# A change to a kernel

A Trainium2 kernel in raw Bass. Each change is traced through the code before it is run; then its result is given, and at the end why.

## The inputs

From the reference program:

~~~python
D_MODEL = 1024
BATCH = 1
SEQ = 512
DEPTH = 1
MIX_WIDTH = D_MODEL
MOBA_WIDTH = MIX_WIDTH // 2
MOBA_HEAD_DIM = 64
MOBA_HEADS = MOBA_WIDTH // MOBA_HEAD_DIM
MOBA_BLOCK = 256
MOBA_TOPK = 3
QUERY_CHUNK = 128
GDN_WIDTH = MIX_WIDTH - MOBA_WIDTH
GDN_HEAD_DIM = 128
GDN_HEADS = GDN_WIDTH // GDN_HEAD_DIM
GDN_CONV = 4
GDN_CHUNK = 64
IN_SPLITS = (MOBA_WIDTH,) * 4 + (GDN_WIDTH,) * 4 + (GDN_HEADS, GDN_HEADS)
IN_WIDTH = sum(IN_SPLITS)
RMS_EPS = 1e-6
NEG_INF = -1e30
CHUNK = 64
EPS = 1e-6
LRU_WIDTH = D_MODEL
LRU_HEADS = 8
LRU_HEAD_DIM = LRU_WIDTH // LRU_HEADS
LRU_CONV = 4
LRU_C = 8.0
CONV_WIDTH = D_MODEL
CONV_GROUPS = 8
CONV_K = 3
N_BRANCHES = 2
IN_COLS = 2 * LRU_WIDTH + 3 * CONV_WIDTH + N_BRANCHES * D_MODEL
PEER_HEADS = 8
PEER_NKEYS = 128
PEER_N = PEER_NKEYS * PEER_NKEYS
PEER_DKEY = 256
PEER_HALF = PEER_DKEY // 2
PEER_TOPK = 16
PEER_BLOCK = 128
_drawn_inputs = setup_inputs
def setup_inputs(seed=0):
    out = dict(first_inputs(seed))
    for name, value in second_inputs(seed + 1).items():
        if name != "x":
            out[name + "_2"] = value
    return out
def setup_inputs(seed=0):
    import zlib
    import numpy as np
    out = dict(_drawn_inputs(seed))
    spreads = {}
    factors = {'norm1_g_2': 2.831,
     'conv_a_b_2': 15.427,
     'b_a_2': 64.0,
     'b_x_2': 64.0,
     'norm2_g_2': 26.392,
     'final_g_2': 8.077}
    for name, (base, spread) in spreads.items():
        noise = np.random.default_rng([zlib.crc32(name.encode()), seed]).standard_normal(out[name].shape)
        drawn = base * np.exp(spread * noise) if base else spread * noise
        out[name] = __import__('jax').numpy.asarray(drawn.astype(out[name].dtype))
    for name, factor in factors.items():
        out[name] = (out[name] * factor).astype(out[name].dtype)
    return out
~~~

## The kernel

This version passes the check below. Parts that the changes do not touch are left out, as marked.

~~~python
from contextlib import ExitStack
import concourse.bass as bass
from concourse import mybir
F32 = mybir.dt.float32
F32R = mybir.dt.float32r
BF16 = mybir.dt.bfloat16
U32 = mybir.dt.uint32
ALU = mybir.AluOpType
ACT = mybir.ActivationFunctionType
AX_X = mybir.AxisListType.X
P = 128
T = 512
TT = T // P
D = 1024
DC = D // P
# ... lines 16 to 20 left out
PROJ = 32
Z_FROM = 24
G_HEADS = 4
G_CONV = 4
BA = 2 * G_HEADS
LEVELS = 7
SEC = 256
L_HEADS = 8
PEER_HEADS, NKEYS, TOPK = 8, 128, 16
EXPERT_TILES = NKEYS
# ... lines 31 to 35 left out
COLS, _at = {}, 0
for _name, _n in (("norm_pre", 8), ("norm1", 8), ("norm2", 8), ("conv", 48), ("conv_a", 32),
                  ("conv_a_b", 8), ("b_a", 8), ("b_x", 8), ("conv_b", 24), ("lam", 8)):
    COLS[_name] = (_at, _n)
    _at += _n
NCOLS = _at
COLS_A = COLS["conv_a"][0]
class Chain:
    def __init__(self, eng, sem, i=None, per=0, done=0):
        self.eng, self.sem, self.i, self.per, self.n, self.done = eng, sem, i, per, 0, done
    def value(self):
        return self.done + self.n if self.i is None else self.i * self.per + (self.done + self.n)
    def add(self, ins):
        self.n += 1
        ins.then_inc(self.sem, 1)
    def wait(self):
        self.eng.wait_ge(self.sem, self.value())
# ... lines 53 to 55 left out
    def end(self):
        assert self.i is None or self.n == self.per, (self.n, self.per)
def after(count):
    return count + 1
class Kit:
    def __init__(self, nc, ctx):
        self.nc, self.ctx, self.used = nc, ctx, []
    def sb(self, name, shape, dt=F32, ctx=None, side=None):
        return (ctx or self.ctx).enter_context(self.nc.sbuf_tensor(name, shape, dt, side=side))
    def sem(self, name):
        self.used.append(self.nc.alloc_semaphore(name=name))
        return self.used[-1]
    def credit(self):
# ... lines 69 to 75 stand in the diff
        self.used = []
    def sems(self, name, n):
        return [self.sem(f"{name}{i}") for i in range(n)]
def refined_rsqrt(chain, dve, out, root, square_sum, tmp, scale):
    chain(dve.tensor_scalar(square_sum, square_sum, scale, EPS, ALU.mult, ALU.add))
    chain(dve.reciprocal(out, root))
# ... lines 82 to 85 left out
class NormAndTurn:
    def __init__(self, nc, k, tag, out, weight, xs, stat, rooted=False):
        self.k, self.out, self.w0, self.xs, self.stat, self.rooted = k, out, COLS[weight][0], xs, stat, rooted
        self.vec, self.sq, self.root, self.scaled, self.turned, self.his, self.los = (
            k.sem(f"{tag}_{n}") for n in ("vec", "sq", "root", "scaled", "turned", "hi", "lo"))
    def squares(self, act, x_in=None):
        k, stat = self.k, self.stat
        for t in range(TT):
            if x_in is not None:
# ... lines 95 to 97 left out
        act.activation(stat[:, TT:2 * TT], stat[:, 0:TT], ACT.Sqrt, scale=1.0 / D, bias=k.eps[:, 0:1]).then_inc(self.root, 1)
    def highs(self, act):
        k = self.k
        for c in range(DC):
            act.wait_ge(self.turned, c + 1)
            act.activation(self.out[0][:, c, :], k.ps[c][:, :], ACT.Copy, scale=k.cols[:, self.w0 + c:self.w0 + c + 1]
                           ).then_inc(self.his, 1)
    def scale(self, dve):
# ... lines 106 to 113 left out
    def lows(self, dve):
        k = self.k
        hi, lo = self.out
        for c in range(DC):
            dve.wait_ge(self.his, c + 1)
            dve.scalar_tensor_tensor(out=lo[:, c, :], in0=k.ps[c][:, :], scalar=k.cols[:, self.w0 + c:self.w0 + c + 1],
                                     in1=hi[:, c, :].bitcast(F32), op0=ALU.mult, op1=ALU.subtract).then_inc(self.los, 1)
# ... lines 121 to 128 left out
    def low_ready(self, pe, c):
        pe.wait_ge(self.los, c + 1)
def project_first(nc, k, io, src, w8, proj, gates, z_raw):
    hi, lo = src
    beta, g = gates
    w_dram = io["w_in"][0].rearrange("(c p) n -> p c n", p=P)
    w0, n_ch = COLS["conv"][0], 3 * G_HEADS
    per, sections = SEC // P, 2
    step = per * sections
    steps = Z_FROM // step
    pairs, unit_pairs = n_ch // 2, G_HEADS
    with ExitStack() as st:
        raw = [k.sb(f"p_raw{b}", [P, DC, SEC], ctx=st) for b in range(sections)]
        whi = [k.sb(f"p_whi{b}", [P, DC, SEC], F32R, ctx=st) for b in range(sections)]
        wlo = [k.sb(f"p_wlo{b}", [P, DC, SEC], F32R, ctx=st) for b in range(sections)]
        w8h, w8l = (k.sb(f"p_w8{n}", [P, DC, BA], F32R, ctx=st) for n in "hl")
        ba_t = k.sb("p_ba_t", [BA, T], ctx=st)
        ba = k.sb("p_ba", [P, TT, BA], ctx=st)
        bias = k.sb("p_bias", [P, 2, G_HEADS], ctx=st)
        z = k.sb("p_z", [P, 3, TT, G_HEADS], ctx=st)
        acc, sq, root = ([k.sb(f"p_{n}{b}", [P, T], ctx=st) for b in range(2)] for n in ("acc", "sq", "root"))
        raw_in, w_hi, w_lo = (k.sems(f"p_{n}", sections) for n in ("raw_in", "w_hi", "w_lo"))
        product, kept = k.sems("p_product", step), k.sems("p_kept", step)
        acc_done, silu_done, squared, summed, rooted, unit = (
            k.sems(f"p_{n}", 2) for n in ("acc_done", "silu_done", "squared", "summed", "rooted", "unit"))
        vec, w8_split, w8_product, ba_kept, bias_in, z_made, z_act, decay_rate, gates_done, masks = (
            k.sem(f"p_{n}") for n in ("vec", "w8_split", "w8_product", "ba_kept", "bias_in", "z_made", "z_act",
                                      "decay_rate", "gates_done", "masks"))
        chunk = lambda i: (i * step + DQ0) % DZ0
        def steps_of(eng, body):
            body(0, False, False, False)
            body(1, True, True, False)
            with eng.Fori(2, steps - 1) as i:
# ... lines 162 to 165 left out
        rows = [k.sb(f"rows{n}", [P, P], ctx=st) for n in range(2)]
        n_first = COLS_A
# ... lines 168 to 175 stand in the diff
            @block.sync
            def _(sp):
                def load(i, b):
                    sp.dma_start(raw[b][:, :, :], w_dram[:, :, bass.ds(chunk(i) * P + b * SEC, SEC)]).then_inc(raw_in[b], 16)
                for t in range(TT):
# ... lines 181 to 186 stand in the diff
                    for b in range(sections):
                        sp.wait_ge(w_lo[b], after(i))
                        load(i, b)
                for b in range(2):
                    sp.dma_start(z_raw[b][:, :, :], w_dram[:, :, (Z0 + b) * P:(Z0 + b + 1) * P]).then_inc(z_in[b], 16)
            @block.gpsimd
            def _(pool):
                pool.memset(k.ident[:, :], 0.0).then_inc(ident_zero, 1)
# ... lines 195 to 200 stand in the diff
                order(pool.memset(k.upto[:, :], 1.0))
                order(pool.affine_select(out=k.upto[:, :], in_=k.upto[:, :], compare_op=ALU.is_ge, fill=0.0,
# ... lines 203 to 212 left out
                        order(pool.affine_select(out=m, in_=m, compare_op=ALU.is_ge, fill=0.0, base=base,
                                                 pattern=[[steps[0], n], [steps[1], 2 * half]], channel_multiplier=cm))
# ... lines 215 to 233 stand in the diff
                        mm = pe.transpose(k.ps[5][:, t * BA:(t + 1) * BA], ba_t[:, t * P:(t + 1) * P], k.ident[0:BA, 0:BA])
# ... lines 235 to 240 stand in the diff
                        pe.wait_ge(kept[n], after(i))
                        for c in range(DC):
                            for w, x in ((whi, hi), (whi, lo), (wlo, hi)):
# ... lines 244 to 250 stand in the diff
                                pe.wait_ge(ba_kept, after(2))
                                pe.wait_ge(squared[h], after(i - 1))
# ... lines 253 to 255 left out
            @block.scalar
            def _(act):
# ... lines 258 to 293 stand in the diff
                        act.activation(proj[:, i * 2 + (DQ0 + h - 2), :], acc[h][:, :], ACT.Silu).then_inc(silu_done[h], 1)
                def body(i, convolved, square, scaled):
                    for n in range(step):
                        act.wait_ge(product[n], after(i + 1))
# ... lines 298 to 306 stand in the diff
                                act.wait_ge(summed[h], after(i - 1))
                                act.wait_ge(unit[h], after(i * 2 - 4))
                                act.activation(root[h][:, :], k.ps[4 + h][:, :], ACT.Sqrt, bias=k.eps[:, 0:1]).then_inc(rooted[h], 1)
# ... lines 310 to 318 left out
            def _(dve):
                dve.memset(k.eps[:, :], EPS).then_inc(values_set, 1)
                dve.memset(k.ones[:, :], 1.0).then_inc(values_set, 1)
                for n, scale in ((0, P ** -0.5), (1, 1.0)):
                    dve.memset(k.qk_scale[:, 2 * n:2 * n + 2], scale).then_inc(values_set, 1)
                dve.wait_ge(values_set, 4)
                dve.wait_ge(rows_turned, 2)
                dve.tensor_copy(k.cols[:, 0:n_first], k.ps[6][:, 0:n_first]).then_inc(cols_done, 1)
                dve.tensor_copy(k.cols[:, n_first:NCOLS], k.ps[7][:, 0:n_rest]).then_inc(cols_done, 1)
                def low(i, b):
                    dve.wait_ge(w_hi[b], after(i + 1))
                    dve.tensor_tensor(wlo[b][:, :, :], raw[b][:, :, :], whi[b][:, :, :].bitcast(F32),
                                      ALU.subtract).then_inc(w_lo[b], 1)
# ... lines 332 to 347 left out
                def body(i, convolved, square, scaled):
                    low(i, 1)
                    if convolved:
                        for n in range(step):
# ... lines 352 to 359 stand in the diff
                            dve.wait_ge(rooted[h], after(i - 1))
                            y = proj[:, i * 2 + (DQ0 + h - 4), :]
# ... lines 362 to 364 left out
                                                     op0=ALU.mult, op1=ALU.mult).then_inc(unit[h], 1)
                dve.wait_ge(cols_done, 2)
# ... lines 367 to 379 stand in the diff
                        dve.wait_ge(bias_in, after(32))
                    dve.tensor_tensor(z[:, 0, t, :], ba[:, t, G_HEADS:BA], bias[:, 1, :], ALU.add).then_inc(z_made, 1)
                order = Chain(dve, gates_done, done=1)
                dve.wait_ge(decay_rate, after(1))
                dve.wait_ge(z_act, after(3))
                order(dve.tensor_scalar(z[:, 0, :, :], z[:, 0, :, :], 0.0, None, ALU.max))
                order(dve.tensor_tensor(z[:, 0, :, :], z[:, 0, :, :], z[:, 2, :, :], ALU.add))
# ... lines 387 to 393 stand in the diff
                body(steps - 1, True, True, True)
def attention(nc, k, io, xt, raw, proj, mixed):
    hi, lo = xt
    w_dram = io["w_in"][0].rearrange("(c p) n -> p c n", p=P)
# ... lines 398 to 400 left out
    with ExitStack() as st:
        whi, wlo = ([k.sb(f"a_{n}{b}", [P, DC, P], F32R, ctx=st) for b in range(2)] for n in ("whi", "wlo"))
        raw_in, w_hi, w_lo = (k.sems(f"a_{n}", 2) for n in ("raw_in", "w_hi", "w_lo"))
        z_product, z_kept = k.sem("a_z_product"), k.sem("a_z_kept")
# ... lines 405 to 413 left out
        steps = [(p, b, qt) for p in range(2) for qt in range(TT) for b in range(2)]
# ... lines 415 to 418 left out
        dist_made, v_turned, v_kept, slopes_made = (k.sem(f"a_{n}") for n in ("dist_made", "v_turned", "v_kept", "slopes_made"))
        pair_ready, scored, logits_made, max_neg, exped, turned, kept_t, weighted, normed, vec = (
            k.sem(f"a_{n}") for n in ("pair_ready", "scored", "logits_made", "max_neg", "exped", "turned", "kept_t",
                                      "weighted", "normed", "vec"))
        k.credit()
        with nc.Block() as block:
            @block.sync
            def _(sp):
                for j, c in enumerate(z_chunks):
                    if j < 2:
                        continue
                    sp.wait_ge(w_lo[j % 2], after(j // 2))
                    sp.dma_start(raw[j % 2][:, :, :], w_dram[:, :, c * P:(c + 1) * P]).then_inc(raw_in[j % 2], 16)
# ... lines 432 to 439 left out
            def _(pe):
# ... lines 441 to 468 left out
                def project(i, n, part):
# ... lines 470 to 476 left out
                    at = (r - 1) * 8 + part * 4
# ... lines 478 to 496 left out
            def _(dve):
# ... lines 498 to 512 left out
                def low(j):
                    dve.wait_ge(w_hi[j % 2], after(j // 2 + 1))
                    dve.tensor_tensor(wlo[j % 2][:, :, :], raw[j % 2][:, :, :], whi[j % 2][:, :, :].bitcast(F32), ALU.subtract
                                      ).then_inc(w_lo[j % 2], 1)
# ... lines 517 to 542 left out
            def _(act):
# ... lines 544 to 548 left out
                def high(j):
                    if j >= 2:
                        act.wait_ge(raw_in[j % 2], after(j // 2 * 16))
                        act.wait_ge(z_product, after(j - 1))
                    act.activation(whi[j % 2][:, :, :], raw[j % 2][:, :, :], ACT.Copy).then_inc(w_hi[j % 2], 1)
# ... lines 554 to 573 left out
def delta_prepare(nc, k, qkv, gates, kept):
    beta, g = gates
    H = G_HEADS
    heads = lambda ap: ap.rearrange("p (h n) -> p h n", h=H)
    with ExitStack() as st:
        two = lambda name: [k.sb(f"d_{name}{a}", [P, H, P], ctx=st) for a in range(2)]
        qst, kst, vst, dec, at, m, mt, x, tmp = (two(n) for n in ("q", "k", "v", "dec", "at", "m", "mt", "x", "tmp"))
# ... lines 581 to 589 left out
        with nc.Block() as block:
# ... lines 591 to 656 left out
            def _(act):
                with act.Fori(0, TT // 2) as i:
# ... lines 659 to 667 left out
                    for a in range(2):
# ... lines 669 to 672 left out
                        for h in range(H):
                            act.activation(kept["kdec"][:, c, h, :], b3[:, h, :], ACT.Copy,
                                           scale=small[a][:, 3, h:h + 1]).then_inc(s["k_kept"][a], 1)
# ... lines 676 to 680 left out
                    for lv in range(1, LEVELS):
                        for a in range(2):
                            act.wait_ge(s["x_ready"][a], after(i * last + lv))
                            act.activation(x[a][:, :, :], heads(k.ps[4 * a][:, :]), ACT.Copy).then_inc(s["x_kept"][a], 1)
# ... lines 685 to 741 left out
def delta_scan(nc, k, gates, kept, qkv, o):
    beta, _ = gates
    H = G_HEADS
    heads = lambda ap: ap.rearrange("p (h n) -> p h n", h=H)
    with ExitStack() as st:
        S = k.sb("s_S", [P, H, P], ctx=st)
        z, vn = (k.sb(f"s_{n}", [P, H, P], ctx=st) for n in ("z", "vn"))
        neg = k.sb("s_neg", [P, TT, H], ctx=st)
        ks, qs, tz, intra, upd, z_done, vn_done, o_kept, o_done, s_done, neg_done = (
            k.sem(f"s_{n}") for n in ("ks", "qs", "tz", "intra", "upd", "z_done", "vn_done", "o_kept", "o_done", "s_done", "neg_done"))
        b = [heads(k.ps[n][:, :]) for n in range(5)]
        with nc.Block() as block:
            @block.tensor
            def _(pe):
                for c in range(TT):
                    tok = slice(c * P, (c + 1) * P)
# ... lines 758 to 782 left out
            def _(dve):
# ... lines 784 to 787 left out
                for c in range(TT):
# ... lines 789 to 797 left out
                    for h in range(H):
                        dve.tensor_scalar(vn[:, h, :], b[2][:, h, :], beta[:, c, h:h + 1], None, ALU.mult).then_inc(vn_done, 1)
# ... lines 800 to 813 left out
            def _(act):
                for c in range(TT):
                    act.wait_ge(intra, c + 1)
                    act.activation(o[:, c, :], k.ps[3][:, :], ACT.Copy).then_inc(o_kept, 1)
def gate_and_turn(nc, k, io, mixed, proj, out, raw):
    hi, lo = out
    H, half = G_HEADS, A_HEADS * A_DH
    with ExitStack() as st:
        sq = k.sb("m_sq", [P, TT, H, P], ctx=st)
        stat = k.sb("m_stat", [P, 4, TT * H], ctx=st)
        norm_w = k.sb("m_norm_w", [P, 1], ctx=st)
        m32 = k.sb("m_m32", [P, 2, T], ctx=st)
        names = ("w_in", "raw_in", "sq_done", "summed", "rooted", "vec", "scaled", "gated", "turned", "m32_done", "hi_done", "lo_done")
        s = {n: k.sem(f"m_{n}") for n in names}
        with nc.Block() as block:
            @block.sync
            def _(sp):
                sp.dma_start(norm_w[:, :], io["gdn_norm_w"].rearrange("a p -> p a")).then_inc(s["w_in"], 16)
                for c in range(2):
                    sp.dma_start(raw[c][:, :], io["w_out"][0, c * P:(c + 1) * P, :]).then_inc(s["raw_in"], 16)
                sp.wait_ge(s["raw_in"], 32)
            @block.scalar
            def _(act):
# ... lines 837 to 840 left out
                act.activation(stat[:, 1, :], stat[:, 0, :], ACT.Sqrt, scale=1.0 / P, bias=k.eps[:, 0:1]).then_inc(s["rooted"], 1)
# ... lines 842 to 844 left out
                for c in range(DC):
                    act.wait_ge(s["m32_done"], c + 1)
                    act.activation(hi[:, c, :], m32[:, c % 2, :], ACT.Copy).then_inc(s["hi_done"], 1)
            @block.vector
            def _(dve):
# ... lines 850 to 870 left out
                for c in range(DC):
                    gate(c + 1)
                    dve.wait_ge(s["hi_done"], c + 1)
                    dve.tensor_tensor(lo[:, c, :], m32[:, c % 2, :], hi[:, c, :].bitcast(F32), ALU.subtract).then_inc(s["lo_done"], 1)
# ... lines 875 to 882 left out
def project_out(nc, k, tag, weight, src, raw, stat_next, post=None, next_loads=()):
    hi, lo = src
    with ExitStack() as st:
        whi, wlo = ([k.sb(f"{tag}_{n}{b}", [P, D], F32R, ctx=st) for b in range(2)] for n in ("whi", "wlo"))
        raw_in, w_hi, w_lo = k.sems(f"{tag}_raw_in", 2), k.sems(f"{tag}_w_hi", 2), k.sems(f"{tag}_w_lo", 2)
        used, summed, next_in, total_squared, total = (
            k.sem(f"{tag}_{n}") for n in ("used", "summed", "next_in", "total_squared", "total"))
        squares = k.sb(f"{tag}_squares", [P, 2, D], ctx=st)
        if post is not None:
            stat = k.sb(f"{tag}_stat", [P, 5, TT], ctx=st)
            halves = k.sb(f"{tag}_halves", [P, TT, 2], ctx=st)
            post_w = k.sb(f"{tag}_post_w", [P, D], ctx=st)
            junk = k.sb(f"{tag}_junk", [P, 2, T], ctx=st)
            normed = k.sb(f"{tag}_normed", [P, 2, T], ctx=st)
            post_in, sq_done, sums_done, rooted, vec, normed_done = (
                k.sem(f"{tag}_{n}") for n in ("post_in", "sq_done", "sums_done", "rooted", "vec", "normed_done"))
        with nc.Block() as block:
            @block.sync
            def _(sp):
                if post is not None:
                    sp.dma_start(post_w[:, :], post.partition_broadcast(P)).then_inc(post_in, 16)
                for c in range(2, DC):
                    sp.wait_ge(w_lo[c % 2], c // 2)
                    sp.dma_start(raw[c % 2][:, :], weight[c * P:(c + 1) * P, :]).then_inc(raw_in[c % 2], 16)
# ... lines 907 to 911 left out
            def _(dve):
                for c in range(DC):
                    b = c % 2
                    if c >= 2:
                        dve.wait_ge(raw_in[b], 16 * (c // 2))
                        dve.wait_ge(used, c - 1)
                    dve.tensor_copy(whi[b][:, :], raw[b][:, :]).then_inc(w_hi[b], 1)
                    dve.wait_ge(w_hi[b], c // 2 + 1)
                    dve.tensor_tensor(wlo[b][:, :], raw[b][:, :], whi[b][:, :].bitcast(F32), ALU.subtract).then_inc(w_lo[b], 1)
                if post is None:
# ... lines 922 to 941 left out
            def _(pe):
                for c in range(DC):
                    b = c % 2
                    pe.wait_ge(w_lo[b], c // 2 + 1)
                    for n in range(2 * TT):
                        t, f = n // 2, slice(n % 2 * T, n % 2 * T + T)
                        for x, w in ((hi, whi), (hi, wlo), (lo, whi)):
                            mm = pe.matmul(k.ps[n][:, :], x[:, c, t * P:(t + 1) * P], w[b][:, f],
                                           start=(c == 0 and x is hi and w is whi), stop=(c == DC - 1 and x is lo))
                        if c == DC - 1:
                            mm.then_inc(summed, 1)
                    if c < DC - 1:
                        mm.then_inc(used, 1)
            @block.scalar
            def _(act):
                if post is not None:
# ... lines 958 to 964 left out
                    act.activation(stat[:, 1, :], stat[:, 0, :], ACT.Sqrt, scale=1.0 / D, bias=k.eps[:, 0:1]).then_inc(rooted, 1)
# ... lines 966 to 976 left out
def mixers(nc, k, io, src, out, raw, out_raw):
    hi, lo = src
    mhi, mlo = out
    w_dram = io["w_in_2"][0].rearrange("(c p) n -> p c n", p=P)
    last = L_HEADS - 1
    with ExitStack() as st:
        whi, wlo = ([k.sb(f"x_{n}{s}", [P, DC, P], F32R, ctx=st) for s in range(7)] for n in ("whi", "wlo"))
# ... lines 984 to 987 left out
        raw_in, w_hi, w_lo, product = (k.sems(f"x_{n}", 7) for n in ("raw_in", "w_hi", "w_lo", "product"))
# ... lines 989 to 996 left out
        norm = NormAndTurn(nc, k, "x_norm", src, "norm1",
# ... lines 998 to 1054 left out
                    chain(dve.tensor_scalar(xc[:, :], p[:, :], col("conv_a", i, 3), col("conv_a_b", i), ALU.mult, ALU.add))
                    for j in (2, 1, 0):
                        d = 3 - j
                        ins = dve.scalar_tensor_tensor(out=xc[:, d:T], in0=p[:, 0:T - d], scalar=col("conv_a", i, j),
                                                       in1=xc[:, d:T], op0=ALU.mult, op1=ALU.add)
# ... lines 1060 to 1067 left out
                    chain(dve.tensor_scalar(yb[:, :], cv[:, :], col("conv_b", i, 2), None, ALU.mult))
                    for j in (1, 0):
                        d = 2 - j
                        chain(dve.scalar_tensor_tensor(out=yb[:, d:T], in0=cv[:, 0:T - d], scalar=col("conv_b", i, j),
                                                       in1=yb[:, d:T], op0=ALU.mult, op1=ALU.add))
# ... lines 1073 to 1167 left out
def choose_experts(nc, k, io, src, chosen, rows, residual, acts):
    H, K, LOW = PEER_HEADS, TOPK, -3.0e38
    hi, lo = src
    keys = io["peer_subkeys_2"][0].rearrange("h s n c -> n (h s) c")
    w_dram = io["peer_wq_2"][0].rearrange("(c p) n -> p c n", p=P)
    steps = 4
# ... lines 1174 to 1178 left out
    with ExitStack() as st:
        raw = [k.sb(f"k_raw{b}", [P, DC, SEC], ctx=st) for b in range(2)]
        whi = [k.sb(f"k_whi{b}", [P, DC, SEC], F32R, ctx=st) for b in range(4)]
        wlo = [k.sb(f"k_wlo{b}", [P, DC, SEC], F32R, ctx=st) for b in range(4)]
# ... lines 1183 to 1209 left out
        raw_in, w_hi, w_lo = k.sems("k_raw_in", 2), k.sems("k_w_hi", 4), k.sems("k_w_lo", 4)
        product, q_kept, scored = k.sems("k_product", per), k.sems("k_q_kept", per), k.sems("k_scored", per)
# ... lines 1212 to 1218 left out
        def low(eng, sec):
            b = sec % 4
            eng.wait_ge(w_hi[b], after(sec // 4 + 1))
            eng.tensor_tensor(wlo[b][:, :, :], raw[sec % 2][:, :, :], whi[b][:, :, :].bitcast(F32), ALU.subtract
                              ).then_inc(w_lo[b], 1)
        gain = k.sb("k_gain", [P, D], ctx=st)
        gain_in, row_made, rows_done = k.sem("k_gain_in"), k.sem("k_row_made"), k.sem("k_rows_done")
        k.credit()
        xs = [a[:, 8 * n:8 * n + 8, :].rearrange("p g n -> p (g n)") for a in (sc[0], rest) for n in range(2)]
        norm = NormAndTurn(nc, k, "k_norm", src, "norm2", xs, k.norm_stat, rooted=True)
        with nc.Block() as block:
# ... lines 1230 to 1326 left out
            def _(act):
                def high(sec):
                    b = sec % 4
                    act.wait_ge(raw_in[sec % 2], after(16 * (sec // 2 + 1)))
                    if sec >= 4:
                        act.wait_ge(product[2 * (sec % 2) + 1], after(sec // 2 - 1))
                    act.activation(whi[b][:, :, :], raw[sec % 2][:, :, :], ACT.Copy).then_inc(w_hi[b], 1)
# ... lines 1334 to 1516 left out
PER = 4
TOK_TILE = 4
CHUNK = 64
# ... lines 1520 to 1522 left out
PIECES = 8
# ... lines 1524 to 1526 left out
def expert_products(nc, k, io, src, chosen, rows, acts, weights, spread, residual, out):
    hi, lo = src
# ... lines 1529 to 1532 left out
    steps = DENSE // TOK_TILE
# ... lines 1534 to 1536 left out
    with ExitStack() as st:
        raw = [k.xh[:, b, :] for b in range(2)]
# ... lines 1539 to 1552 left out
        def loop(eng, body, chunk=lambda c: None):
# ... lines 1554 to 1590 left out
        with nc.Block() as block:
            @block.sync
            def _(sp):
# ... lines 1594 to 1600 left out
                def load_weighting(n, u):
                    at = bass.ds(n * PER + u, 1)
# ... lines 1603 to 1636 left out
            def _(pool):
# ... lines 1638 to 1652 left out
                def store(c, piece):
                    at, slot = piece * (NKEYS // PIECES), c % 2 * CHUNK
# ... lines 1655 to 1749 left out
            def _(dve):
                def low(n, u):
                    b, before = place(n, u)
                    for f in range(2):
                        dve.wait_ge(s["hi_done"][b], after(before * 2 + (f + 1)))
                        dve.tensor_tensor(ulo[b][:, 4 * f:4 * f + 4, :], k.ps[2 * b + f][:, :].rearrange("p (c n) -> p c n", c=4),
                                          uhi[b][:, 4 * f:4 * f + 4, :].bitcast(F32), ALU.subtract).then_inc(s["lo_done"][b], 1)
# ... lines 1757 to 1802 left out
                def weigh_next(n, u):
                    to, at = (u + 1) % PER, (n * PER + (u + 1)) % EXPERT_TILES
# ... lines 1805 to 1861 left out
            def _(act):
                def high(n, u):
                    b, before = place(n, u)
                    act.wait_ge(s["product"][b], after(before))
                    for f in range(2):
                        act.wait_ge(s["turned"][b], after(before * 2 + (f + 1)))
                        act.activation(uhi[b][:, 4 * f:4 * f + 4, :], k.ps[2 * b + f][:, :].rearrange("p (c n) -> p c n", c=4),
                                       ACT.Copy).then_inc(s["hi_done"][b], 1)
# ... lines 1870 to 1920 left out
def build(nc, io, out):
    with ExitStack() as ctx:
        k = Kit(nc, ctx)
        k.ps = [ctx.enter_context(nc.psum_tensor(f"bank{b}", [P, T], F32)) for b in range(8)]
        k.ident = k.sb("ident", [P, P])
        k.cols = k.sb("cols", [P, NCOLS])
        k.eps = k.sb("eps", [P, 1])
# ... lines 1928 to 1932 left out
        with ExitStack() as st:
# ... lines 1934 to 1936 left out
            k.qk_scale = k.sb("qk_scale", [P, G_HEADS], ctx=st)
            w8 = k.sb("w8", [P, DC, BA], ctx=st)
            mixed = k.sb("mixed", [P, TT, D], ctx=st)
            proj = k.sb("proj", [P, PROJ, T], ctx=st)
            gates = (k.sb("beta", [P, TT, G_HEADS], ctx=st), k.sb("g", [P, TT, G_HEADS], ctx=st))
            with ExitStack() as st2:
                xt = (k.sb("xt_hi", [P, DC, T], F32R, ctx=st2), k.sb("xt_lo", [P, DC, T], F32R, ctx=st2))
                z_raw = [k.sb(f"z_raw{b}", [P, DC, P], ctx=st2) for b in range(2)]
                project_first(nc, k, io, xt, w8, proj, gates, z_raw)
# ... lines 1946 to 1949 left out
            with ExitStack() as st2:
                qkv = proj[:, DQ0:DZ0, :]
                kept = {n: proj[:, at:at + TT, :].rearrange("p c (h n) -> p c h n", h=G_HEADS)
                        for n, at in (("intra", Q0), ("inv", K0), ("kdec", V0))}
                kept["v"] = k.sb("kept_v", [P, TT, G_HEADS, P], ctx=st2)
                kept["rates"] = k.sb("kept_rates", [P, TT, 2, G_HEADS], ctx=st2)
# ... lines 1956 to 1981 left out
        with ExitStack() as st:
            chosen = k.sb("chosen", [P, 3, DENSE + TOK_TILE], ctx=st)
            rows = {"x": k.sb("row_x", [P, D], ctx=st), "index": k.sb("row_index", [P, P], U32, ctx=st),
                    "weight": k.sb("row_weight", [P, P], ctx=st)}
            xt = (k.sb("xt3_hi", [P, DC, T], F32R, ctx=st), k.sb("xt3_lo", [P, DC, T], F32R, ctx=st))
            choose_experts(nc, k, io, xt, chosen, rows, residual, acts)
            k.end_stage()
            spread = k.sb("u_spread", [P, NKEYS, P], ctx=st)
            rows["dot"] = k.sb("row_dot", [P, P], ctx=st)
            rows["slots"] = [k.sb(f"row_slot{n}", [P, D], ctx=st) for n in range(SLOTS)]
            expert_products(nc, k, io, xt, chosen, rows, acts, weights, spread, residual, out)
            k.end_stage()
_INS = ["x", "norm_pre_w", "w_in", "conv_w", "a_log", "dt_bias", "gdn_norm_w", "w_out", "norm_post_w", "norm1_g_2",
        "w_in_2", "conv_a_w_2", "conv_a_b_2", "w_a_2", "b_a_2", "w_x_2", "b_x_2", "lru_lambda_2", "conv_b_w_2",
        "w_out_2", "norm2_g_2", "peer_wq_2", "peer_subkeys_2", "peer_u_2", "peer_v_2", "final_g_2"]
def kernel(**inputs):
    import numpy as _np
    import concourse.bacc as _bacc
    from concourse.bass_utils import run_bass_kernel_spmd as _run
    nc = _bacc.Bacc("TRN2", target_bir_lowering=False, num_devices=1)
    arrays, io = {}, {}
    for name in _INS:
        a = _np.ascontiguousarray(inputs[name])
        arrays[f"in_{name}_dram"] = a
        io[name] = nc.dram_tensor(f"in_{name}_dram", a.shape, mybir.dt.from_np(a.dtype), kind="ExternalInput").ap()
# ... lines 2007 to 2010 left out
~~~

## The check

Each version is built for the chip and then run in the instruction-level simulator with its race detector on. The run must end, and the outputs must be finite and agree with the reference within bounds. A version can fail by a data race, a semaphore race, a deadlock, NaN or inf, wrong values, a read of memory that it has not written, or a refusal by the build. The simulator fills memory that was never written with NaN and refuses most reads of bytes that still belong to an earlier tile.

## Change 1, to the kernel above

~~~diff
--- before.py
+++ after.py
@@ -69,7 +69,6 @@
         engines = (self.nc.sync, self.nc.scalar, self.nc.vector, self.nc.tensor)
         for n, sem in enumerate(self.used):
             engines[n % len(engines)].sem_inc(sem, 1)
-        self.nc.all_engine_barrier()
     def end_stage(self):
         self.nc.clear_and_free_semaphores(self.used)
         self.nc.all_engine_barrier()
@@ -168,8 +167,19 @@
         n_rest = NCOLS - n_first
         k.credit()
         x_in = k.sems("x_in", TT)
-        rows_in, w8_in, ident_zero, ident_done, row_made, values_set, rows_turned, cols_done = (
-            k.sem(n) for n in ("rows_in", "w8_in", "ident_zero", "ident_done", "row_made", "values_set", "rows_turned", "cols_done"))
+        warm = k.sb("p_warm", [P, 1], ctx=st)
+        rows_in, other_rows_in, w8_in, ident_zero, ident_done, row_made, values_set, rows_turned, cols_done = (
+            k.sem(n) for n in ("rows_in", "other_rows_in", "w8_in", "ident_zero", "ident_done", "row_made", "values_set", "rows_turned", "cols_done"))
+        vectors = (("norm_pre", io["norm_pre_w"]), ("norm1", io["norm1_g_2"]), ("norm2", io["norm2_g_2"]),
+                   ("conv", io["conv_w"].rearrange("a k c -> a (k c)")),
+                   ("conv_a", io["conv_a_w_2"].rearrange("a k c -> a (k c)")),
+                   ("conv_a_b", io["conv_a_b_2"]), ("b_a", io["b_a_2"]), ("b_x", io["b_x_2"]),
+                   ("conv_b", io["conv_b_w_2"].rearrange("a k c -> a (k c)")), ("lam", io["lru_lambda_2"]))
+        def load_rows(eng, some, arrived):
+            for name, rows_of in some:
+                r0, n = COLS[name]
+                tile, r0 = (rows[0], r0) if r0 < n_first else (rows[1], r0 - n_first)
+                eng.dma_start(tile[r0:r0 + n, :], rows_of.rearrange("a (c p) -> (a c) p", p=P)).then_inc(arrived, 16)
         late = proj[:, Q0:Q0 + DC, :].rearrange("p (t a) n -> p t (a n)", t=TT)
         norm = NormAndTurn(nc, k, "p_norm", src, "norm_pre", [late[:, t, :] for t in range(TT)], stat)
         with nc.Block() as block:
@@ -181,6 +191,7 @@
                     sp.dma_start(k.xh[:, t, :], io["x"][0, t * P:(t + 1) * P, :]).then_inc(x_in[t], 16)
                 for b in range(sections):
                     load(0, b)
+                sp.dma_start(w8[:, :, :], w_dram[:, :, PROJ * P:PROJ * P + BA]).then_inc(w8_in, 16)
                 for n, name in enumerate(("a_log", "dt_bias")):
                     sp.dma_start(bias[:, n, :], io[name][0].partition_broadcast(P)).then_inc(bias_in, 16)
                 with sp.Fori(1, steps) as i:
@@ -195,6 +206,7 @@
                 pool.wait_ge(ident_zero, 1)
                 pool.affine_select(out=k.ident[:, :], in_=k.ident[:, :], compare_op=ALU.not_equal, fill=1.0,
                                    base=0, pattern=[[-1, P]], channel_multiplier=1).then_inc(ident_done, 1)
+                load_rows(pool, vectors[4:], other_rows_in)
                 pool.iota(k.row[:, :], [[1, NKEYS]], base=0, channel_multiplier=0,
                           allow_small_or_imprecise_dtypes=True).then_inc(row_made, 1)
                 order = Chain(pool, masks, done=1)
@@ -215,19 +227,30 @@
             @block.tensor
             def _(pe):
                 pe.wait_ge(ident_done, 1)
-                pe.wait_ge(rows_in, 160)
+                pe.wait_ge(rows_in, 16 * 4)
+                pe.wait_ge(other_rows_in, 16 * 6)
                 pe.transpose(k.ps[6][:, 0:n_first], rows[0][0:n_first, :], k.ident[0:n_first, 0:n_first]).then_inc(rows_turned, 1)
                 pe.transpose(k.ps[7][:, 0:n_rest], rows[1][0:n_rest, :], k.ident[0:n_rest, 0:n_rest]).then_inc(rows_turned, 1)
                 pe.wait_ge(cols_done, 2)
                 pe.wait_ge(values_set, 4)
                 norm.tensor(pe)
-                norm.low_ready(pe, DC - 1)
-                pe.wait_ge(w8_split, after(2))
-                for c in range(DC):
-                    for w, x in ((w8h, hi), (w8h, lo), (w8l, hi)):
-                        mm = pe.matmul(k.ps[4][0:BA, :], w[:, c, :], x[:, c, :], start=(c == 0 and w is w8h and x is hi),
-                                       stop=(c == DC - 1 and w is w8l))
-                mm.then_inc(w8_product, 1)
+                def first_product():
+                    pe.wait_ge(w_hi[0], after(1))
+                    for c in range(DC):
+                        norm.low_ready(pe, c)
+                        for x in (hi, lo):
+                            pe.matmul(k.ps[0][:, :], whi[0][:, c, 0:P], x[:, c, :], start=(c == 0 and x is hi), stop=False)
+                    pe.wait_ge(w_lo[0], after(1))
+                    for c in range(DC):
+                        mm = pe.matmul(k.ps[0][:, :], wlo[0][:, c, 0:P], hi[:, c, :], start=False, stop=(c == DC - 1))
+                    mm.then_inc(product[0], 1)
+                def gate_product():
+                    pe.wait_ge(w8_split, after(2))
+                    for c in range(DC):
+                        for w, x in ((w8h, hi), (w8h, lo), (w8l, hi)):
+                            mm = pe.matmul(k.ps[4][0:BA, :], w[:, c, :], x[:, c, :], start=(c == 0 and w is w8h and x is hi),
+                                           stop=(c == DC - 1 and w is w8l))
+                    mm.then_inc(w8_product, 1)
                 def turn_gates():
                     pe.wait_ge(ba_kept, after(1))
                     for t in range(TT):
@@ -235,6 +258,9 @@
                     mm.then_inc(w8_product, 1)
                 def body(i, convolved, square, scaled):
                     for n in range(step):
+                        if isinstance(i, int) and i == n == 0:
+                            first_product()
+                            continue
                         b, j = n // per, n % per
                         if j == 0:
                             pe.wait_ge(w_lo[b], after(i + 1))
@@ -244,7 +270,9 @@
                                 mm = pe.matmul(k.ps[n][:, :], w[b][:, c, j * P:(j + 1) * P], x[:, c, :],
                                                start=(c == 0 and w is whi and x is hi), stop=(c == DC - 1 and w is wlo))
                         mm.then_inc(product[n], 1)
-                        if n == 0 and isinstance(i, int) and i == 0:
+                        if n == 1 and isinstance(i, int) and i == 0:
+                            gate_product()
+                        if n == 2 and isinstance(i, int) and i == 0:
                             turn_gates()
                         if n == 0 and scaled:
                             for h in range(2):
@@ -258,36 +286,30 @@
                 def high(i, b):
                     act.wait_ge(raw_in[b], after(i * 16 + 16))
                     act.activation(whi[b][:, :, :], raw[b][:, :, :], ACT.Copy).then_inc(w_hi[b], 1)
-                for name, rows_of in (("norm_pre", io["norm_pre_w"]), ("norm1", io["norm1_g_2"]), ("norm2", io["norm2_g_2"]),
-                                      ("conv", io["conv_w"].rearrange("a k c -> a (k c)")),
-                                      ("conv_a", io["conv_a_w_2"].rearrange("a k c -> a (k c)")),
-                                      ("conv_a_b", io["conv_a_b_2"]), ("b_a", io["b_a_2"]), ("b_x", io["b_x_2"]),
-                                      ("conv_b", io["conv_b_w_2"].rearrange("a k c -> a (k c)")), ("lam", io["lru_lambda_2"])):
-                    r0, n = COLS[name]
-                    tile, r0 = (rows[0], r0) if r0 < n_first else (rows[1], r0 - n_first)
-                    act.dma_start(tile[r0:r0 + n, :], rows_of.rearrange("a (c p) -> (a c) p", p=P)).then_inc(rows_in, 16)
-                act.dma_start(w8[:, :, :], w_dram[:, :, PROJ * P:PROJ * P + BA]).then_inc(w8_in, 16)
+                load_rows(act, vectors[:4], rows_in)
                 act.wait_ge(values_set, 1)
+                act.activation(warm[:, :], k.eps[:, :], ACT.Sqrt)
                 norm.squares(act, x_in)
-                high(0, 0)
                 act.wait_ge(cols_done, 2)
                 norm.highs(act)
                 high(0, 1)
-                act.wait_ge(w8_product, after(1))
-                act.activation(ba_t[:, :], k.ps[4][0:BA, :], ACT.Copy).then_inc(ba_kept, 1)
-                act.wait_ge(w8_product, after(2))
-                act.activation(ba[:, :, :], k.ps[5][:, 0:TT * BA].rearrange("p (t n) -> p t n", t=TT), ACT.Copy
-                               ).then_inc(ba_kept, 1)
-                act.wait_ge(ba_kept, after(2))
-                act.activation(beta[:, :, :], ba[:, :, 0:G_HEADS], ACT.Sigmoid)
-                act.wait_ge(z_made, after(TT))
-                act.activation(z[:, 1, :, :], z[:, 0, :, :], ACT.Abs).then_inc(z_act, 1)
-                act.wait_ge(z_act, after(1))
-                act.activation(z[:, 1, :, :], z[:, 1, :, :], ACT.Exp, scale=-1.0).then_inc(z_act, 1)
-                act.wait_ge(z_act, after(2))
-                act.activation(z[:, 2, :, :], z[:, 1, :, :], ACT.Ln, bias=1.0).then_inc(z_act, 1)
-                act.wait_ge(bias_in, after(32))
-                act.activation(bias[:, 0, :], bias[:, 0, :], ACT.Exp).then_inc(decay_rate, 1)
+                def gate_inputs():
+                    act.wait_ge(w8_product, after(1))
+                    act.activation(ba_t[:, :], k.ps[4][0:BA, :], ACT.Copy).then_inc(ba_kept, 1)
+                def gate_rates():
+                    act.wait_ge(w8_product, after(2))
+                    act.activation(ba[:, :, :], k.ps[5][:, 0:TT * BA].rearrange("p (t n) -> p t n", t=TT), ACT.Copy
+                                   ).then_inc(ba_kept, 1)
+                    act.wait_ge(ba_kept, after(2))
+                    act.activation(beta[:, :, :], ba[:, :, 0:G_HEADS], ACT.Sigmoid)
+                    act.wait_ge(z_made, after(TT))
+                    act.activation(z[:, 1, :, :], z[:, 0, :, :], ACT.Abs).then_inc(z_act, 1)
+                    act.wait_ge(z_act, after(1))
+                    act.activation(z[:, 1, :, :], z[:, 1, :, :], ACT.Exp, scale=-1.0).then_inc(z_act, 1)
+                    act.wait_ge(z_act, after(2))
+                    act.activation(z[:, 2, :, :], z[:, 1, :, :], ACT.Ln, bias=1.0).then_inc(z_act, 1)
+                    act.wait_ge(bias_in, after(32))
+                    act.activation(bias[:, 0, :], bias[:, 0, :], ACT.Exp).then_inc(decay_rate, 1)
                 def silu(i):
                     for h in range(2):
                         act.wait_ge(acc_done[h], after(i))
@@ -298,9 +320,17 @@
                         act.activation(proj[:, chunk(i) + n, :], k.ps[n][:, :], ACT.Copy).then_inc(kept[n], 1)
                         if n % per == per - 1 and not (isinstance(i, int) and i == steps - 1):
                             high(i + 1, n // per)
-                        if n == 2 and convolved:
-                            if isinstance(i, int) and i == 1:
+                        if isinstance(i, int) and i == 0:
+                            if n == 1:
+                                gate_inputs()
+                            if n == 2:
+                                gate_rates()
+                        if isinstance(i, int) and i == 1:
+                            if n == 1:
                                 silu(1)
+                            if n == 3:
+                                silu(2)
+                        elif n == 2 and convolved:
                             silu(i + 1)
                         if n == 1 and scaled:
                             for h in range(2):
@@ -352,8 +382,9 @@
                             dve.wait_ge(kept[n], after(i))
                         if isinstance(i, int) and i == 1:
                             convolve(1)
+                            low(i + 1, 0)
                         convolve(i + 1)
-                    if not (isinstance(i, int) and i == steps - 1):
+                    if not (isinstance(i, int) and i in (1, steps - 1)):
                         low(i + 1, 0)
                     if scaled:
                         for h in range(2):
@@ -367,13 +398,16 @@
                 for t in range(TT):
                     dve.wait_ge(x_in[t], 16)
                 norm.scale(dve)
+                dve.wait_ge(raw_in[0], after(16))
+                dve.tensor_copy(whi[0][:, :, :], raw[0][:, :, :]).then_inc(w_hi[0], 1)
+                norm.lows(dve)
+                low(0, 0)
                 dve.wait_ge(w8_in, 16)
                 dve.tensor_copy(w8h[:, :, :], w8[:, :, :]).then_inc(w8_split, 1)
                 dve.wait_ge(w8_split, after(1))
                 dve.tensor_tensor(w8l[:, :, :], w8[:, :, :], w8h[:, :, :].bitcast(F32), ALU.subtract).then_inc(w8_split, 1)
-                low(0, 0)
-                norm.lows(dve)
                 low(0, 1)
+                low(1, 0)
                 for t in range(TT):
                     if t == 0:
                         dve.wait_ge(ba_kept, after(2))
@@ -387,7 +421,6 @@
                 for t in range(TT):
                     order(dve.scalar_tensor_tensor(out=g[:, t, :], in0=z[:, 0, t, :], scalar=-1.0, in1=bias[:, 0, :],
                                                    op0=ALU.mult, op1=ALU.mult))
-                low(1, 0)
                 body(1, True, True, False)
                 with dve.Fori(2, steps - 1) as i:
                     body(i, True, True, True)
~~~

### Trace

1. Hunks in order.
- `credit`: `all_engine_barrier()` removed after the `sem_inc(sem, 1)` loop.
- Setup: `warm` [P,1], `other_rows_in`, `vectors`, `load_rows`.
- sync: the `w8` load moves here. pool: loads `vectors[4:]`.
- tensor: row waits split 64 + 96; `first_product` (bank 0), `gate_product` (bank 4) after n=1, `turn_gates` (bank 5) after n=2.
- scalar: four row loads, `warm` Sqrt, no `high(0, 0)`; gate work moves into body 0; `silu(1)`/`silu(2)` go to n=1/n=3 of body 1.
- vector: writes `whi[0]`, runs `lows` before `low(0, 0)`, `low(1, 0)` before the gates, `low(2, 0)` between `convolve(1)` and `convolve(2)`.

2. Credit without the barrier. Can a wait pass too early? `after(n)` needs n+1. A missing credit lowers the value, so it only delays a wait; n+1 real increments also imply the n required. The credits are on sync, scalar, vector and tensor and wait on nothing. `x_in`, `rows_in`, `w8_in` and the norm semaphores are made after `credit`, and their waits use plain counts.

3. Can different increments meet one wait? `w_hi[0]` at `low(0, 0)` needs 2: the credit and the vector copy, as the scalar increment comes much later. `product[0]` needs 2: the credit and one product, since the next waits on `kept[0]`. `w_lo[0]` on sync at i=1 needs 2, and the second `low` needs that load first. `w8_split` after(2)=3 and `z_made` after(4)=5 need every increment.

4. Later stages. `z_product` at `high(2)` needs 2 and by value could count two products, but the scalar queue first waits `raw_in` 17, whose DMA waits for `w_lo[0]`, which vector raises after its credits, `z_product`'s among them. In `expert_products`, `turned[b]` for f=0 needs 2 and f=1 may supply a second real increment. Whether the credit is ordered first depends on its allocation index and on omitted lines. Data stay safe either way; a possible semaphore report stays as a residual risk.

5. Row loads. The first four take 8+8+8+48 = 72 rows = `COLS_A`, all in `rows[0]`, 4×16 = 64. The other six take 32+8+8+8+24+8 = 88 rows in `rows[1]`, 6×16 = 96. PE waits for both counts before either transpose. Plain HBM-to-SBUF copies are legal on the Pool queue, and the dtype is unchanged.

6. `warm`. Its input `k.eps` is written by the first vector memset and `values_set` ≥ 1 precedes the read; nothing reads `warm`. It adds 4 bytes per partition; the full sum needs omitted allocations and cannot be formed.

7. `whi[0]` on vector. `raw_in[0]` ≥ 17 covers the credit and the first load. `tensor_copy` into F32R is the form `project_out` already has. The DMA overwriting `raw[0]` waits `w_lo[0]` ≥ 2, signalled by `low(0, 0)` after the copy. Scalar's `high(1, 0)` overwrites `whi[0]` only after `product[1]`, so PE is finished with both halves and `low(0, 0)` is finished too.

8. Bank 0. Does `first_product` write while a norm reader is still there? For c=0, `low_ready` requires `los` ≥ 1; that low waited `his` ≥ 1, so both readers of bank 0 have finished. Other readers are on banks 1 to 7. By c=7 every low is done, hence banks 1, 4 and 5 are free afterwards. The start flag appears once, at c=0 with hi; 16 + 8 matmuls cover the same three terms as before, only reordered. The skipped `kept[0]` wait at i=0 asked only for the credit.

9. Trip 0. Vector: `whi[0]`, lows, `low(0, 0)`, w8 split, `low(0, 1)`, whose `w_hi[1]` comes from scalar's `high(0, 1)` before its body. PE: product 0, product 1, then `gate_product` with `w8_split` at 3. Scalar n=1: keeps bank 1, then `high(1, 0)` waits `raw_in[0]` 33, which sync loads after `w_lo[0]` = 2; then `gate_inputs` waits `w8_product` 2. Vector's `low(1, 0)` can therefore proceed. PE n=2 uses `w_lo[1]` = 2, then `turn_gates` waits `ba_kept` 2. Scalar `gate_rates` gets `w8_product` 3 and sets `ba_kept` 3. Vector has passed `low(1, 0)` and supplies `z_made` 5. `z_act` and `decay_rate` then release vector. No cycle.

10. WAR on `wlo[0]`: `low(1, 0)` waits `w_hi[0]` 3, signalled after `product[1]`; PE's reads are over. Later use of banks 4/5 by the sums is behind `ba_kept` after(2).

11. Trip 1. Vector: `low(1, 1)` needs `high(1, 1)` from scalar n=3 of body 0, then `kept` ≥ 2, `convolve(1)`, then `low(2, 0)` waiting `w_hi[0]` 4. Scalar n=1 executes `high(2, 0)` before `silu(1)`; its load needs `w_lo[0]` 3, already given by `low(1, 0)`. It does not need `convolve(2)`. `silu(1)` has `convolve(1)`. `convolve(2)` may then reuse `acc`, and n=3 runs `high(2, 1)` before `silu(2)`. The hidden squaring lines are undecided, though `silu(1)` is now earlier.

12. Middle and last. At i=2 the scalar `elif` gives `silu(3)` at n=2 as before. Vector's exclusion `i in (1, steps - 1)` leaves one `low(2, 0)` and none beyond the end. At i=5 no `high` is issued, matching it.

13. The `proj` norm region: `lows` and the products follow the completed transposes, so early keeps cannot overwrite a live `late` tile.

14. Weighing: no certain fault in printed lines. The riskiest memory access is the early write of bank 0, closed by `norm.low_ready(pe, c)`. The riskiest synchronization change is the credit barrier, where counts stay safe but a detector complaint over an unordered credit is possible. The forecast is a pass.

Verdict before the run: it passes the check (chance of passing: 66 in 100).

### Result

The version failed with a semaphore race.

~~~text
SemaphoreRace: DVE (I-1922) waits for semaphore $109 a_v_turned >= 2, which can be met by Activation (I-1291) (incremented it to 1), PE (I-1331) (incremented it to 2) and also by PE (I-1331) (incremented it to 2), PE (I-1335) (incremented it to 3), PE (I-1339) (incremented it to 4), PE (I-1343) (incremented it to 5): on hardware the wait may pass after either.
~~~

## Trying a fix

Step 4 found the mechanism. On `a_v_turned` (`$109`), the scalar credit (I-1291) is unordered against PE's I-1331 and I-1335, so DVE's wait for 2 can count two turns. Every credit must precede stage work: restoring the barrier in `credit()` covers all callers; patching `a_v_turned` covers one.

~~~diff
--- before.py
+++ after.py
@@ -70,4 +70,5 @@
         for n, sem in enumerate(self.used):
             engines[n % len(engines)].sem_inc(sem, 1)
+        self.nc.all_engine_barrier()
     def end_stage(self):
         self.nc.clear_and_free_semaphores(self.used)
~~~

The barrier puts every credit before the stage's first real increment, so `a_v_turned` >= 2 means the credit plus one turn, and other credited counts regain that order. It takes no space and adds no count. The reordered gate, `silu` and `low` work stays and its printed waits form no cycle. The remaining risk is a second fault in the omitted convolution or squaring lines; a pass is likelier. Chance of passing: 87 in 100.

The patched version passed the check.

The run confirms that the restored barrier clears the report with the rest of change 1 in place; the patched version was not run on a chip. It cures the fault but gives up the removal of the barrier, so no engine starts a stage's block before the credits are in. "Every credit must precede stage work" is too strong: a credit ordered after a wait that does not need it is safe too. Issuing a credit from its semaphore's only producer is an untried alternative.

## Why change 1 failed

For a wait for at least a count, an increment that the wait did not count is safe when it is ordered after the wait, or after the increments that the wait counted. Here the uncounted PE increment is ordered after neither, because nothing orders it after the credit.

Before the change, the `all_engine_barrier()` at the end of `credit()` gave that order. The barrier in `end_stage` comes before the next stage's credits, so it cannot replace it.

By the code's arithmetic a chip would not be harmed by this wait (not run): `after(n)` is n+1, and a missing credit only makes it demand one more PE increment. The old clear is still ordered before the credits by the `end_stage` barrier. Only the checker objects.

The trace in hindsight. Step 2 stopped too early. It asked "Can a wait pass too early?" and answered "A missing credit lowers the value, so it only delays a wait". That is true of the data, but the check also fails a wait that different increments can meet. Step 3 asked that question only of `project_first`.

Step 4 carried it to two later waits. It saw for `turned[b]` that "f=1 may supply a second real increment", which is the mechanism reported, and then set it aside as a residual risk. The rest of `attention` was not visited, although `v_turned` is named there ahead of `k.credit()` and `with nc.Block() as block:`. The wait and the PE increments on it are in left-out lines; the message shows them.

The printed code shows that the credits come from four engines and that, once the barrier is gone, nothing joins them before the block. A wait that counts a credit which nothing orders before it is exposed where its producers can supply one increment more, and that increment is ordered neither after the wait nor after the credit. Step 14 called the complaint "possible" and still forecast a pass, although the check lists a semaphore race as a failure. The patched version restores the barrier and passes.

To carry over. When a barrier after initial semaphore increments is removed, check each wait for a producer that can supply the missing count itself. A wait that is safe for the data can still be a semaphore race to the checker.
